# A change to a kernel

A Trainium2 kernel in Tile for eight cores. Each change is traced through the code before it is run; then its result is given, and at the end why.

## The inputs

From the reference program:

~~~python
D_MODEL = 1024
BATCH = 1
SEQ = 512
DEPTH = 1
PLE_DIM = 256
N_HEADS = 8
HEAD_DIM = 64
N_KV_HEADS = 2
HEADS_PER_GROUP = N_HEADS // N_KV_HEADS
L_CMP = 32
D_STRIDE = 16
CMP_HIDDEN = 256
L_SLC = 64
N_SEL = 16
WINDOW = 512
Q_BLOCK = 128
N_BUCKETS = 32
MAX_EXACT = N_BUCKETS // 2
MAX_DISTANCE = 128
D_CONV = D_MODEL // 2
CONV_WIDTH = 31
D_FF = 2816
FFN_CONV_WIDTH = 3
EPS = 1e-6
NEG = -1e30
FORCE = 1e4
N_CONV_IN = 2 * D_CONV
N_Q = N_HEADS * HEAD_DIM
N_KV = 6 * N_KV_HEADS * HEAD_DIM
N_NSA_GATE = 3 * N_HEADS
N_MERGE = 2 * D_MODEL
N_IN = N_CONV_IN + N_Q + N_KV + N_NSA_GATE + N_MERGE
kernel_name = "hybrid_conformer_nsa_gated_block"
_first_inputs = setup_float32
_narrow_inputs = setup_float32
~~~

The reference program's inputs, by name, type and shape, before any split over the cores:

~~~text
x: bfloat16 [1, 512, 1024]
p: bfloat16 [1, 1, 512, 256]
rel_bias: bfloat16 [32, 8]
norm_mix: bfloat16 [1, 1024]
w_in: bfloat16 [1, 1024, 4376]
conv_dw_w: bfloat16 [1, 31, 512]
conv_dw_b: bfloat16 [1, 512]
conv_ln_g: bfloat16 [1, 512]
conv_ln_b: bfloat16 [1, 512]
w_conv_out: bfloat16 [1, 512, 1024]
cmp_pe_k: bfloat16 [1, 32, 64]
cmp_pe_v: bfloat16 [1, 32, 64]
w_ck1: bfloat16 [1, 2048, 256]
w_ck2: bfloat16 [1, 256, 64]
w_cv1: bfloat16 [1, 2048, 256]
w_cv2: bfloat16 [1, 256, 64]
w_attn_out: bfloat16 [1, 512, 1024]
w_out: bfloat16 [1, 1024, 1024]
norm_ffn: bfloat16 [1, 1024]
w_up: bfloat16 [1, 1024, 5632]
ffn_dw_w: bfloat16 [1, 3, 5632]
ffn_dw_b: bfloat16 [1, 5632]
w_down: bfloat16 [1, 2816, 1024]
norm_ple: bfloat16 [1, 1024]
w_ple_gate: bfloat16 [1, 1024, 1024]
w_ple: bfloat16 [1, 256, 1024]
norm_final: bfloat16 [1024]
~~~

## The kernel

This version passes the check below. Parts that the changes do not touch are left out, as marked.

~~~python
import numpy as np
import ml_dtypes
from concourse import mybir
import concourse.bass as bass
BF = mybir.dt.bfloat16
F32 = mybir.dt.float32
FR = mybir.dt.float32r
ALU = mybir.AluOpType
ACTF = mybir.ActivationFunctionType
AX = mybir.AxisListType
GROUPS = [list(range(8))]
W8 = ("core_a", "core_b", "hbm")
W4 = ("core_b", "hbm")
EPS = 1e-6
def input_shard_spec():
    return {
        "p": (None, None, W8, None),
        "rel_bias": (None, W8),
        "conv_dw_w": (None, None, W8),
        "conv_dw_b": (None, W8),
        "conv_ln_g": (None, W8),
        "conv_ln_b": (None, W8),
# ... lines 23 to 41 left out
def kernel(tc, ins, outs):
# ... lines 43 to 54 left out
    c_gm = nc.inline_tensor(gm)
    MULT, ADD, SUB, MAX, POW = ALU.mult, ALU.add, ALU.subtract, ALU.max, ALU.pow
    V, A, P, T, S = nc.vector, nc.scalar, nc.gpsimd, nc.tensor, nc.sync
    def stt(out, in0, s, in1, op0, op1, eng=None, **kw):
        return (eng or V).scalar_tensor_tensor(out=out, in0=in0, scalar=s, in1=in1, op0=op0, op1=op1, **kw)
    def ts(out, in0, s1, s2=None, op0=MULT, op1=None, eng=None):
        if s2 is None:
            return (eng or V).tensor_scalar(out=out, in0=in0, scalar1=s1, scalar2=None, op0=op0)
        else:
            return (eng or V).tensor_scalar(out=out, in0=in0, scalar1=s1, scalar2=s2, op0=op0, op1=op1)
    def tt(out, in0, in1, op, eng=None):
        return (eng or V).tensor_tensor(out=out, in0=in0, in1=in1, op=op)
    with tc.sbuf_pool(name="sb", bufs=1) as pool, \
            tc.tile_pool(name="ps", bufs=1, space=bass.MemoryType.PSUM) as psp, \
            tc.tile_pool(name="dr", bufs=1, space=bass.MemoryType.DRAM) as drp:
        def sb(shape, dt, name, tag=None):
            return pool.tile(shape, dt, name=name, tag=tag or name)
        def pg(shape, dt, name):
            return psp.tile(shape, dt, name=name, tag="g", bufs=7)
        wps = psp.tile([128, 512], F32, name="wps", tag="w", bufs=1)
        def warm(lhs, rhs, n):
            for _ in range(n):
                T.matmul(wps[0:lhs.shape[1], 0:rhs.shape[1]], lhs, rhs, start=True, stop=True)
        def gate(dma, inst):
            tc.add_manual_dep(dma.ins, inst.ins.name, mybir.DependencyInfo(mybir.DependencyClass.Sync, mybir.DependencyReason.DATA), reason="pace bulk loads")
        def send(sem, dst, src, pattern):
            kw = {"repeat": pattern} if "S" not in pattern.split("->")[0] else {"rearrange": pattern}
            n = cc.remote_dma_broadcast_einops(dst, src, remote_sem=cc.sems[sem], **kw)
            cc.wait_inc(cc.sems[sem], n, acquire=[dst])
        AG, A2A = "R p f -> S p R f", "R p S f -> S p R f"
        mats = sb([128, 448], BF, "mats")
        eye = mats[:, 0:128]
        eye2 = mats[:, 128:192]
        rev = mats[:, 320:448]
# ... lines 89 to 92 left out
        st3 = sb([32, 2, 64], BF, "st3")
        st4 = sb([8, 384], BF, "st4")
        hot = sb([33, 1040], BF, "hot")
        relc = sb([33, 1], BF, "relc")
        gmt = sb([128, 2], F32, "gmt")
        order = tc.manual_schedule()
        order.__enter__()
# ... lines 100 to 102 left out
        A.dma_start(out=mats[:], in_=c_mat[:, :])
        A.dma_start(out=st1[:], in_=ins["norm_mix"][0].rearrange("(k p) -> k p", p=128))
        nc.scalar.preload_act_table_set("exp_and_others")
        for i in range(2):
            S.dma_start(out=xr[:, i, :], in_=x[0, 128 * i:128 * i + 128, :])
        S.dma_start(out=relc[0:32, :], in_=ins["rel_bias"][:, :])
        S.dma_start(out=hot[:], in_=c_hot[:, :])
        for i in range(2, 4):
            S.dma_start(out=xr[:, i, :], in_=x[0, 128 * i:128 * i + 128, :])
        warm(wz[:, 0:128], wz[:], 7)
        pid = nc.partition_id()
        gid = pid // 4
        o64 = gid * 64
        wi = ins["w_in"][0].rearrange("(k p) c -> p k c", p=128)
        zp_cm = tc.sbuf_pool(name="zp", bufs=1)
        zp = zp_cm.__enter__()
        def zt(shape, dt, name, tag=None):
            return zp.tile(shape, dt, name=name, tag=tag or name)
        r_kk = zt([128, 8, 2, 64], BF, "r_kk")
        r_q = zt([128, 8, 68], BF, "r_q")
        r_v = zt([128, 8, 2, 64], BF, "r_v")
        r_a = zt([128, 8, 2, 64], BF, "r_a")
        r_u = zt([128, 8, 2, 64], BF, "r_u")
        r_m = zt([128, 8, 256], BF, "r_m")
        r_c1 = zt([128, 32, 64], BF, "r_c1")
        r_c2 = zt([64, 2, 64], BF, "r_c2")
        w_kk = zt([128, 8, 2, 64], FR, "w_kk")
        w_q = zt([128, 8, 68], FR, "w_q")
        w_v = zt([128, 8, 2, 64], FR, "w_v")
        w_a = zt([128, 8, 2, 64], FR, "w_a")
        w_u = zt([128, 8, 2, 64], FR, "w_u")
        w_m = zt([128, 8, 256], FR, "w_m")
        wc1 = zt([128, 32, 64], FR, "wc1")
        wc2 = zt([64, 2, 64], FR, "wc2")
        xT = zt([128, 8, 512], FR, "xT")
        blk = zt([128, 32, 32], FR, "blk")
        for j in range(2):
            S.dma_start(out=r_kk[:, :, j, :], in_=wi[:, :, bass.ds(o64 + (1792 + 256 * j), 64)])
        S.dma_start(out=r_q[:, :, 0:64], in_=wi[:, :, bass.ds(pid * 64 + 1024, 64)])
        S.dma_start(out=r_q[:, :, 64:68], in_=wi[:, :, bass.ds(pid * 3 + 2304, 4)])
        for j in range(2):
            S.dma_start(out=r_a[:, :, j, :], in_=wi[:, :, bass.ds(o64 + (1536 + 128 * j), 64)])
        for j in range(2):
            S.dma_start(out=r_v[:, :, j, :], in_=wi[:, :, bass.ds(o64 + (1920 + 256 * j), 64)])
        P.dma_start(out=st2[0:31, :], in_=ins["conv_dw_w"][0])
        P.dma_start(out=st2[31:32, :], in_=ins["conv_dw_b"][:, :])
        P.dma_start(out=st2[32:33, :], in_=ins["conv_ln_g"][:, :])
        P.dma_start(out=st2[33:34, :], in_=ins["conv_ln_b"][:, :])
        P.dma_start(out=brow[:], in_=ins["conv_dw_b"][:, :])
        P.dma_start(out=st3[:, 0, :], in_=ins["cmp_pe_k"][0])
        P.dma_start(out=st3[:, 1, :], in_=ins["cmp_pe_v"][0])
        xo = sb([128, 512], BF, "xo")
        pr = sb([64, 256], BF, "pr")
# ... lines 156 to 159 left out
        gl = sb([128, 512], BF, "gl")
        ones = sb([128, 128], FR, "ones")
        onesf = sb([128, 128], F32, "onesf")
        onesb = sb([1, 128], BF, "onesb")
        mhalf = sb([128, 4], F32, "mhalf")
        A2 = sb([128, 544], BF, "A2")
        rowv = sb([1, 1040], BF, "rowv")
        scr = drp.tile([1, 1040], BF, name="scr")
        tb = sb([128, 912], BF, "tb")
        gcol = sb([128, 8], F32, "gcol")
        ss = sb([128, 4], F32, "ss")
        junk = sb([128, 1024], BF, "junk", tag="shA")
        junk2 = sb([128, 1024], BF, "junk2", tag="shB")
        rst = sb([128, 4], F32, "rst")
        dg = sb([128, 4, 128], FR, "dg")
        eye4 = sb([4, 4], FR, "eye4")
        RB = sb([128, 512], F32, "RB")
        pe = sb([128, 32], F32, "pe")
        cw = sb([128, 34], F32, "cw")
        wv = sb([128, 16], BF, "wv")
        lng = sb([128, 2], F32, "lng")
        D = sb([128, 16, 64], BF, "D")
        kk = sb([128, 512], FR, "kk")
        qq = sb([128, 512], FR, "qq")
        za = sb([128, 512], FR, "za")
        vT = sb([128, 512], BF, "vT")
        vv = sb([128, 4, 128], BF, "vv")
        gT = sb([4, 512], FR, "gT")
        gt = sb([128, 4, 4], F32, "gt")
        hx = sb([64, 2, 32], F32, "hx")
        h2 = sb([64, 2, 32], F32, "h2")
        hg = sb([64, 2, 32], FR, "hg")
        ck = sb([64, 96], FR, "ck")
        cka = sb([64, 8, 96], FR, "cka")
        stl = sb([128, 8], F32, "stl")
        sta = sb([128, 8, 8], F32, "sta")
        gid_e = sb([64, 2, 64], FR, "gid_e")
        kc = sb([64, 32], FR, "kc")
        vc = sb([32, 64], BF, "vc")
        cm = sb([128, 4], F32, "cm")
        csum = sb([128, 4], F32, "csum")
        Pc = sb([128, 4, 32], BF, "Pc")
        rc = sb([128, 4], F32, "rc")
        cmask = sb([128, 1], F32, "cmask")
        PcT = sb([32, 4, 128], BF, "PcT")
        mga = sb([128, 8, 2, 64], BF, "mga")
        sred = sb([128, 8], F32, "sred")
# ... lines 207 to 211 left out
        PR = [sb([128, 2, 128 * i + 128], BF, "PR%d" % i) for i in range(4)]
# ... lines 213 to 216 left out
        dgs = sb([128, 4, 3, 128], BF, "dgs")
# ... lines 218 to 225 left out
        V.memset(mhalf[:], -0.5)
        V.memset(wv[:], 0.0)
        V.memset(blk[:, :, 31:32].bitcast(F32), 0.0)
        V.memset(ck[:].bitcast(F32), 0.0)
        V.memset(st4[:, 352:384], 0.0)
        V.memset(cmask[:], 1.0)
        V.memset(A2[:], 0.0)
        V.tensor_copy(ones[:], onesf[:])
        V.tensor_copy(foldr[:], mats[:, 192:320])
        V.tensor_copy(eye4[:], eye[0:4, 0:4])
        P.affine_select(out=cmask[:], in_=cmask[:], compare_op=ALU.is_ge, fill=0.0, base=-31, pattern=[[0, 1]], channel_multiplier=1)
        def sq(i, eng):
            if eng is A:
                A.activation(junk[:], xr[:, i, :], ACTF.Square, accum_out=ss[:, i:i + 1])
            else:
                stt(junk2[:], xr[:, i, :], 1.0, xr[:, i, :], MULT, MULT, accum_out=ss[:, i:i + 1])
        sq(0, A)
        pt = pg([128, 8], BF, "ptg")
        T.transpose(pt[:], st1[:], eye[0:8, 0:8])
        V.tensor_copy(gcol[:], pt[:])
        def xt(h, k2):
            pt = pg([128, 2, 256], BF, "ptx")
            for j in range(2):
                for i in range(2):
                    T.transpose(pt[:, j, 128 * i:128 * i + 128], xr[:, 2 * h + i, 128 * (2 * k2 + j):128 * (2 * k2 + j) + 128], eye)
            for j in range(2):
                k = 2 * k2 + j
                if j == 0:
                    ts(xT[:, k, 256 * h:256 * h + 256], pt[:, j], gcol[:, k:k + 1])
                else:
                    A.activation(xT[:, k, 256 * h:256 * h + 256], pt[:, j], ACTF.Copy, scale=gcol[:, k:k + 1])
        for k2 in range(4):
            xt(0, k2)
        pbs = []
        for o, n in ((0, 512), (512, 512), (1024, 16)):
            ps = pg([1, 512], F32, "pbias")
            T.matmul(ps[:, 0:n], relc[:], hot[:, o:o + n], start=True, stop=True)
            pbs.append((ps, o, n))
        for b_, (ps, o, n) in enumerate(pbs):
            (A.copy if b_ != 1 else V.tensor_copy)(rowv[:, o:o + n], ps[:, 0:n])
        P.tensor_copy(w_kk[:, 0:4], r_kk[:, 0:4])
        P.dma_start(out=scr[:, :], in_=rowv[:])
        for k2 in range(4):
            xt(1, k2)
        V.tensor_copy(w_kk[:, 4:8], r_kk[:, 4:8])
        sq(1, V)
        sq(2, A)
        sq(3, A)
        P.tensor_copy(w_q[:], r_q[:])
        P.tensor_copy(w_a[:], r_a[:])
        ts(rst[:], ss[:], 1.0 / 1024, EPS, MULT, ADD)
        tt(rst[:], rst[:], mhalf[:], POW, eng=P)
        sf = scr[:, :]
        P.dma_start(out=tb[:], in_=bass.AP(sf.tensor, sf.offset, [[1, 128], [1, 912]]))
        for j in range(2):
            S.dma_start(out=r_u[:, :, j, :], in_=wi[:, :, bass.ds(pid * 64 + 512 * j, 64)])
        S.dma_start(out=r_c1[0:64, :, :], in_=ins["w_ck1"][0].rearrange("(l d) h -> d l h", d=64))
        S.dma_start(out=r_c1[64:128, :, :], in_=ins["w_cv1"][0].rearrange("(l d) h -> d l h", d=64))
        S.dma_start(out=r_c2[:, 0, :], in_=ins["w_ck2"][0])
        S.dma_start(out=r_c2[:, 1, :], in_=ins["w_cv2"][0])
        S.dma_start(out=gmt[:], in_=c_gm[bass.ds(pid, 1), :].broadcast_to([128, 2]))
        P.tensor_copy(w_v[:], r_v[:])
        def zmm(wk, name, m=128):
            ps = pg([128, 512], F32, name)
            for k in range(8):
                T.matmul(ps[0:m, :], wk(k), xT[:, k, :], start=k == 0, stop=k == 7)
            return ps
        def fl(w):
            return lambda k: w[:, k].rearrange("p j c -> p (j c)")
        zkk = zmm(fl(w_kk), "zkk")
        pt = pg([64, 34], BF, "ptc")
        T.transpose(pt[:], st2[:], eye[0:34, 0:34])
        V.tensor_copy(cw[0:64, :], pt[:])
        V.tensor_copy(cw[64:128, :], pt[:])
        ts(wv[0:64, :], cw[0:64, 0:31:2], 0.5)
        ts(wv[64:128, 1:16], cw[64:128, 1:31:2], 0.5)
        ts(lng[:], cw[:, 32:34], 0.5)
        pt = pg([128, 32], BF, "ptp")
        T.transpose(pt[:], st3[:].rearrange("l j d -> l (j d)"), eye[0:32, 0:32])
        V.tensor_copy(pe[:], pt[:])
        zq = pg([128, 512], F32, "zq")
        for k in range(8):
            g_q = T.matmul(zq[0:68, :], w_q[:, k], xT[:, k, :], start=k == 0, stop=k == 7)
        for i in range(4):
            ts(dg[:, i, :], eye, rst[:, i:i + 1])
        zza = pg([128, 512], F32, "zza")
        prb = pg([128, 512], F32, "prb")
        for k in range(8):
            if k == 1:
                for i in range(4):
                    g_w = T.matmul(prb[:, 128 * i:128 * i + 128], ones[:], dg[:, i, :], start=True, stop=True)
            T.matmul(zza[:], fl(w_a)(k), xT[:, k, :], start=k == 0, stop=k == 7)
        A.copy(RB[:], prb[:])
        def bulk(g, out, in_):
            gate(S.dma_start(out=out, in_=in_), g)
        bulk(g_q, out=r_m[:], in_=wi[:, :, bass.ds(pid * 256 + 2328, 256)])
        for b_, nm_ in ((0, "w_conv_out"), (64, "w_attn_out")):
            for q in range(4):
                bulk(g_w, out=wca[b_:b_ + 64, 2 * q:2 * q + 2, :], in_=ins[nm_][0].rearrange("(r p) c -> p r c", p=64)[:, 2 * q:2 * q + 2, :])
        def ld_out(g, q):
            bulk(g, out=wout[:, 2 * q:2 * q + 2, :], in_=ins["w_out"][0].rearrange("(k p) c -> p k c", p=128)[:, 2 * q:2 * q + 2, :])
        ld_out(g_w, 0)
        ld_out(g_w, 1)
        for h in range(2):
            bulk(g_w, out=xo[64 * h:64 * h + 64, :], in_=x[0, bass.ds(pid * 64, 64), 512 * h:512 * h + 512])
        bulk(g_w, out=pr[:], in_=ins["p"][0, 0])
        for nm_, t in (("norm_ffn", gf), ("norm_ple", gp), ("norm_final", gl)):
            src = ins[nm_]
            for h in range(2):
                v = src[0:1, 512 * h:512 * h + 512] if nm_ != "norm_final" else src[512 * h:512 * h + 512].unsqueeze(0)
                bulk(g_w, out=t[64 * h:64 * h + 64, :], in_=v.broadcast_to([64, 512]))
        for gv in range(2):
            bulk(g_w, out=st4[3 * gv:3 * gv + 3, 0:352], in_=ins["ffn_dw_w"][0][:, bass.ds(pid * 352 + 2816 * gv, 352)])
            bulk(g_w, out=st4[6 + gv:7 + gv, 0:352], in_=ins["ffn_dw_b"][:, bass.ds(pid * 352 + 2816 * gv, 352)])
        P.tensor_copy(w_u[:], r_u[:])
        tt(kk[:], zkk[:], RB[:], MULT)
        stt(qq[0:64, :], zq[0:64, :], 0.125, RB[0:64, :], MULT, MULT)
        A.copy(qq[64:128, :], qq[0:64, :])
        tt(gT[:], zq[64:68, :], RB[64:68, :], MULT)
        zzv = zmm(fl(w_v), "zzv")
        P.tensor_copy(wc1[:, 0:16], r_c1[:, 0:16])
        tt(za[:], zza[:], RB[:], MULT)
        zav = za[:].rearrange("p (c l) -> p c l", l=16)
        P.tensor_copy(wc1[:, 16:32], r_c1[:, 16:32])
        for q in range(2):
            tt(blk[:, 16 * q:16 * q + 16, 0:31], zav[:, q:q + 31, :].rearrange("p c l -> p l c"),
               pe[:, 16 * q:16 * q + 16].unsqueeze(2).to_broadcast([128, 16, 31]), ADD, eng=(V, P)[q])
        P.tensor_copy(wc2[:], r_c2[:])
        tt(D[:], eye2.unsqueeze(1).to_broadcast([128, 16, 64]), wv[:].unsqueeze(2).to_broadcast([128, 16, 64]), MULT, eng=P)
        sps = {}
        def scores(i):
            n = 128 * (i + 1)
            sp = [pg([128, 512], F32, "sps%d" % b) for b in range(2)]
            sps[i] = sp
            for b in range(2):
                T.matmul(sp[b][:, 0:n], qq[64 * b:64 * b + 64, 128 * i:128 * i + 128], kk[64 * b:64 * b + 64, 0:n], start=True, stop=False)
            for b in range(2):
                T.matmul(sp[b][:, 0:n], rev, tb[:, 384 - 128 * i:384 - 128 * i + n], start=False, stop=True)
        def softmax(i):
            n = 128 * (i + 1)
            for b in range(2):
                V.tensor_reduce(out=nm[:, i, b:b + 1], in_=sps[i][b][:, 0:n], axis=AX.X, op=MAX, negate=True)
                A.activation(PR[i][:, b, 0:n], sps[i][b][:, 0:n], ACTF.Exp, bias=nm[:, i, b:b + 1], accum_out=sm[:, i, b:b + 1])
        def scales(i):
            V.reciprocal(rs[:, i, :], sm[:, i, :])
            tt(rs[:, i, :], rs[:, i, :], gt[:, i, 1:3], MULT)
            for b in range(2):
                ts(dgs[:, i, b, :], eye, rs[:, i, b:b + 1])
        def transp(i):
            n = 128 * (i + 1)
            pts = PTs[i]
            for b in range(2):
                ps = pg([128, 512], F32, "pPT")
                for j in range(i + 1):
                    T.matmul(ps[:, 128 * j:128 * j + 128], PR[i][:, b, 128 * j:128 * j + 128], dgs[:, i, b, :], start=True, stop=True)
                if b == 0 and i > 1:
                    V.tensor_copy(pts[:, b, 0:n], ps[:, 0:n])
                else:
                    A.copy(pts[:, b, 0:n], ps[:, 0:n])
        def values(i):
            for b in range(2):
                for j in range(i + 1):
                    T.matmul(po[i // 2][64:128, i % 2, :], vv[:, j, 64 * b:64 * b + 64], PTs[i][:, b, 128 * j:128 * j + 128], start=i % 2 == 0 and b == 0 and j == 0, stop=False)
        def mergegate(j, ps=None):
            ps = ps or zmm(lambda k: w_m[:, k, 128 * j:128 * j + 128], "zm%d" % j)
            tmp = sb([128, 512], F32, "mtmp%d" % j, tag="sh" + "CD"[j])
            tt(tmp[:], ps[:], RB[:], MULT)
            A.activation(mgt[:, :, j, :], tmp[:].rearrange("p (s f) -> p s f", s=8), ACTF.Tanh, scale=0.5)
            send(3 + j, mga[:, :, j, :], mgt[:, :, j, :], A2A)
        scores(0)
        softmax(0)
        pgt = pg([128, 4, 4], F32, "pgt")
        for i in range(4):
            T.matmul(pgt[:, i, :], gT[:, 128 * i:128 * i + 128], eye4[:], start=True, stop=True)
        A.activation(gt[:], pgt[:], ACTF.Tanh, scale=0.5)
        zzu = zmm(fl(w_u), "zu")
        tt(vT[:], zzv[:], RB[:], MULT)
        ts(gt[:], gt[:], 0.5, 0.5, MULT, ADD)
        scales(0)
        pvt = pg([128, 4, 128], BF, "pvt")
        for i in range(4):
            T.transpose(pvt[:, i, :], vT[:, 128 * i:128 * i + 128], eye)
        uz = sb([128, 512], F32, "uz", tag="shA")
        tu = sb([64, 512], F32, "tu", tag="shB")
        tt(uz[:], zzu[:], RB[:], MULT)
        A.activation(tu[:], uz[64:128, :], ACTF.Tanh, scale=0.5)
        scores(1)
        softmax(1)
        stt(A2[0:64, 32:544], tu[:], 1.0, uz[0:64, :], ADD, MULT)
        P.tensor_copy(w_m[:, :, 0:128], r_m[:, :, 0:128])
        P.tensor_copy(A2[64:128, 33:544], A2[0:64, 32:543])
        scores(2)
        softmax(2)
        A.copy(vv[:], pvt[:])
        P.tensor_copy(w_m[:, :, 128:256], r_m[:, :, 128:256])
        for j in range(2):
            ts(gid_e[:, j, :], eye[0:64, 0:64], gmt[0:64, j:j + 1], eng=P)
        scales(1)
        ph = [pg([64, 32], F32, "ph%d" % j) for j in range(2)]
        for l in range(32):
            for j in range(2):
                T.matmul(ph[j][:], wc1[64 * j:64 * j + 64, l, :], blk[64 * j:64 * j + 64, l, :], start=l == 0, stop=l == 31)
        pcv = pg([128, 4, 64], F32, "pcv")
        def conv(i):
            T.matmul(pcv[:, i, :], onesb[:], brow[:], start=True, stop=False)
            for m in range(16):
                T.matmul(pcv[:, i, :], A2[:, 2 + 2 * m + 128 * i:2 + 2 * m + 128 * i + 128], D[:, m, :], start=False, stop=m == 15)
        for i in range(3):
            conv(i)
        for j in range(2):
            V.tensor_copy(hx[:, j, :], ph[j][:])
        tt(h2[:], hx[:], hx[:], MULT)
        ts(h2[:], h2[:], 0.044715, 1.0, MULT, ADD)
        tt(h2[:], h2[:], hx[:], MULT)
        A.activation(h2[:], h2[:], ACTF.Tanh, scale=0.7978845608028654)
        scales(2)
        stt(hg[:], h2[:], 1.0, hx[:], ADD, MULT)
        pk = pg([64, 96], F32, "pk")
        T.matmul(pk[:, 0:32], wc2[:, 0, :], hg[:, 0, :], start=True, stop=True)
        T.matmul(pk[0:32, 32:96], hg[:, 1, :], wc2[:, 1, :], start=True, stop=True)
        A.copy(ck[:, 0:32], pk[:, 0:32])
        A.copy(ck[0:32, 32:96], pk[0:32, 32:96])
        send(0, cka[:], ck[:], AG)
        conv(3)
        sqt = sb([128, 4, 64], F32, "sqt", tag="shC")
        V.tensor_reduce(out=stl[:, 0:4], in_=pcv[:], axis=AX.X, op=ADD)
        A.activation(sqt[:], pcv[:], ACTF.Square)
        V.tensor_reduce(out=stl[:, 4:8], in_=sqt[:], axis=AX.X, op=ADD)
        send(1, sta[:], stl[:], AG)
        transp(0)
        transp(1)
        scores(3)
        softmax(3)
        transp(2)
        mgt = sb([128, 8, 2, 64], BF, "mgt", tag="hot")
        po = [pg([128, 2, 128], F32, "po%d" % j) for j in range(2)]
        values(0)
        values(1)
        pk2 = pg([64, 96], F32, "pk2")
        for r in range(8):
            g_bulk = T.matmul(pk2[:], gid_e[:, r // 4, :], cka[:, r, :], start=r == 0, stop=r == 7)
        ld_out(g_bulk, 2)
        ld_out(g_bulk, 3)
        wpl = sb([128, 2, 1024], BF, "wpl", tag="xr")
        bulk(g_bulk, out=wpl[:], in_=ins["w_ple"][0].rearrange("(k p) c -> p k c", p=128))
        V.tensor_copy(kc[:], pk2[:, 0:32])
        V.tensor_copy(vc[:], pk2[0:32, 32:96])
        V.tensor_reduce(out=sred[:], in_=sta[:].rearrange("p r f -> p f r"), axis=AX.X, op=ADD)
        ts(sred[:], sred[:], 1.0 / 512)
        tt(lv[:], sred[:, 0:4], sred[:, 0:4], MULT)
        stt(lv[:], sred[:, 4:8], EPS, lv[:], ADD, SUB)
        tt(lv[:], lv[:], mhalf[:], POW, eng=P)
        values(2)
        scales(3)
        pcb = pg([128, 4, 32], F32, "pcb")
        for i in range(4):
            T.matmul(pcb[:, i, :], qq[0:64, 128 * i:128 * i + 128], kc[:], start=True, stop=False)
            T.matmul(pcb[:, i, :], rev, tb[:, 415 - 128 * i:415 - 128 * i + 497:16], start=False, stop=True)
        V.tensor_reduce(out=cm[:], in_=pcb[:], axis=AX.X, op=MAX, negate=True)
        for i in range(4):
            A.activation(Pc[:, i, :], pcb[:, i, :], ACTF.Exp, bias=cm[:, i:i + 1], accum_out=csum[:, i:i + 1])
        transp(3)
        stt(nmu[:], sred[:, 0:4], -1.0, lv[:], MULT, MULT)
        for i in range(4):
            A.activation(cn[:, i, :], pcv[:, i, :], ACTF.Identity, scale=lv[:, i:i + 1], bias=nmu[:, i:i + 1])
        zm0 = zmm(lambda k: w_m[:, k, 0:128], "zm0")
        V.reciprocal(rc[:], csum[:])
        tt(rc[:], rc[:], gt[:, :, 0], MULT)
        tt(rc[:, 0:1], rc[:, 0:1], cmask[:], MULT)
        for i in (2, 3):
            ts(dgs[:, i, 2, :], eye, rc[:, i:i + 1], eng=P)
        values(3)
        pcn = [pg([64, 2, 128], BF, "pcn%d" % j) for j in range(2)]
        for i in range(4):
            T.transpose(pcn[i // 2][:, i % 2, :], cn[:, i, :], eye)
        ppc = [pg([32, 2, 128], F32, "pPc%d" % j) for j in range(2)]
        for i in range(4):
            if i < 2:
                ts(dgs[:, i, 2, :], eye, rc[:, i:i + 1])
            T.matmul(ppc[i // 2][:, i % 2, :], Pc[:, i, :], dgs[:, i, 2, :], start=True, stop=True)
        mergegate(0, zm0)
        ld = sb([64, 2, 256], F32, "ld", tag="shA")
        th = sb([64, 2, 256], F32, "th", tag="shB")
        for h in range(2):
            A.activation(th[:, h], pcn[h][:].rearrange("p i r -> p (i r)"), ACTF.Tanh, scale=lng[0:64, 0:1], bias=lng[0:64, 1:2])
            ts(ld[:, 1 - h], pcn[1 - h][:].rearrange("p i r -> p (i r)"), lng[0:64, 0:1], lng[0:64, 1:2], MULT, ADD)
        V.tensor_copy(PcT[:, 0:2], ppc[0][:])
        A.copy(PcT[:, 2:4], ppc[1][:])
        for i in range(4):
            T.matmul(po[i // 2][64:128, i % 2, :], vc[:], PcT[:, i, :], start=False, stop=i % 2 == 1)
        for h in range(2):
            stt(ao[0:64, 256 * h:256 * h + 256], th[:, h], 1.0, ld[:, h], ADD, MULT)
        A.copy(ao[64:128, 256:512], po[1][64:128].rearrange("p i r -> p (i r)"))
        V.tensor_copy(ao[64:128, 0:256], po[0][64:128].rearrange("p i r -> p (i r)"))
        send(2, aoa[:], ao[:].rearrange("p (s f) -> p s f", s=8), A2A)
        mergegate(1)
        y0 = sb([128, 8, 64], F32, "y0", tag="shC")
        y1 = sb([128, 8, 64], F32, "y1", tag="shD")
# ... lines 524 to 532 left out
        for h in range(2):
            d = slice(4 * h, 4 * h + 4)
            stt(y1[:, d], mga[:, 2 * h:2 * h + 2].rearrange("p r j f -> p (r j) f"), 1.0, yc[h][:], ADD, MULT)
            stt(y0[:, d], mga[:, 4 + 2 * h:6 + 2 * h].rearrange("p r j f -> p (r j) f"), 1.0, ya[h][:], ADD, MULT)
            g_up = tt(yT[:, d], y1[:, d], y0[:, d], ADD)
        def rowmm(lhs, w, nk, name, kmap=lambda k: k):
            ps = pg([128, 512], F32, name)
            for k in range(nk):
                for h in range(2):
                    T.matmul(ps[64 * h:64 * h + 64, :], lhs[:, k, :], w[:, kmap(k), 512 * h:512 * h + 512], start=k == 0, stop=k == nk - 1)
            return ps
        x1 = sb([128, 512], F32, "x1")
        px = [pg([128, 256], F32, "px1") for _ in range(2)]
        for n in range(2):
            for k in range(8):
                for h in range(2):
                    T.matmul(px[n][64 * h:64 * h + 64, :], yT[:, k, :], wout[:, k, 512 * h + 256 * n:512 * h + 256 * n + 256], start=k == 0, stop=k == 7)
        zp_cm.__exit__(None, None, None)
        with tc.sbuf_pool(name="fp", bufs=1, reuse_waits="tile") as fp:
            def ft(shape, dt, name, tag=None):
                return fp.tile(shape, dt, name=name, tag=tag or name)
# ... lines 554 to 561 left out
            def rstd(xt, name):
                s2 = ft([128, 2], FR, name + "s")
                with nc.allow_low_precision(reason="sums of squares feed a float32r matmul"):
                    for h in range(2):
                        A.activation(jk[:, 256 * h:256 * h + 256], xt[:, 256 * h:256 * h + 256], ACTF.Square, accum_out=s2[:, h:h + 1])
                return rfin(s2, name)
            def rfin(s2, name):
                ps = pg([128, 1], F32, name + "p")
                for h in range(2):
                    T.matmul(ps[:], foldr[:], s2[:, h:h + 1], start=h == 0, stop=h == 1)
                rr = ft([128, 1], F32, name + "r")
                ts(rr[:], ps[:], EPS, op0=ADD)
                tt(rr[:], rr[:], mhalf[:, 0:1], POW, eng=P)
                return rr
# ... lines 576 to 620 left out
            def upmm(ps, t, gv, q):
                m = 128 if t < 2 else 96
                for k in range(4):
                    T.matmul(ps[0:m, :], wup[:, kmap[4 * q + k], 352 * gv + 128 * t:352 * gv + 128 * t + m], hav[q][:, :, k, :], start=q == 0 and k == 0, stop=q == 1 and k == 3)
            def upevac(ps, t, gv):
                m = 128 if t < 2 else 96
                ac = ft([128, 512], F32, "ac%d%d" % (t, gv), tag="ac%d" % ((2 * t + gv) % 4))
                ev = A.activation(ac[0:m], ps[0:m], ACTF.Identity, bias=fw[0:m, t, 6 + gv:7 + gv], scale=fw[0:m, t, 3 * gv + 2:3 * gv + 3])
                stt(ac[0:m, 1:512], ps[0:m, 0:511], fw[0:m, t, 3 * gv + 1:3 * gv + 2], ac[0:m, 1:512], MULT, ADD)
                stt(ac[0:m, 2:512], ps[0:m, 0:510], fw[0:m, t, 3 * gv:3 * gv + 1], ac[0:m, 2:512], MULT, ADD)
                res[t, gv] = ac
                return ev
            def upact(t):
                m = 128 if t < 2 else 96
                A.activation(res[t, 0][0:m], res[t, 0][0:m], ACTF.Gelu_apprx_tanh)
                tt(act[0:m, t, :], res[t, 0][0:m], res[t, 1][0:m], MULT)
# ... lines 637 to 657 left out
            def dn01(q, u):
                pdt = pg([128, 2, 256], F32, "pdn")
                pd[q, u] = pdt
                for t in range(2):
                    for j in range(2):
                        s = 2 * u + j
                        for h in range(2):
                            T.matmul(pdt[64 * h:64 * h + 64, j, :], act[:, t, 64 * s:64 * s + 64], wdn[:, t, 512 * h + 256 * q:512 * h + 256 * q + 256],
                                     start=t == 0 and j == 0, stop=False)
            def dn2(q, u):
                for j in range(2):
                    s = 2 * u + j
                    for h in range(2):
                        T.matmul(pd[q, u][64 * h:64 * h + 64, j, :], act[0:96, 2, 64 * s:64 * s + 64], wdn[0:96, 2, 512 * h + 256 * q:512 * h + 256 * q + 256],
                                 start=False, stop=j == 1)
                (V.tensor_copy if u % 2 == 0 else A.copy)(ds_[q][:, 2 * u:2 * u + 2, :], pd[q, u][:])
# ... lines 674 to 688 left out
            def gatemm(q):
                for k in range(4 * q, 4 * q + 4):
                    for h in range(2):
                        T.matmul(pgl[64 * h:64 * h + 64, :], xnT[q][:, k % 4, :], wpg[:, kmap[k], 512 * h:512 * h + 512], start=k == 0, stop=k == 7)
# ... lines 693 to 735 left out
~~~

## The check

Each version is built for the chip and then run in the instruction-level simulator with its race detector on. The run must end, and the outputs must be finite and agree with the reference within bounds. A version can fail by a data race, a semaphore race, a deadlock, NaN or inf, wrong values, a read of memory that it has not written, or a refusal by the build. The simulator fills memory that was never written with NaN and refuses most reads of bytes that still belong to an earlier tile. Tile gives a tile its slot at its first write; tiles of one tag take their slots in the order in which the code first writes them, while other ready work may be reordered; a deadlock over slots is found when the kernel is built.

## Change 1, to the kernel above

~~~diff
--- before.py
+++ after.py
@@ -137,13 +137,18 @@
         xT = zt([128, 8, 512], FR, "xT")
         blk = zt([128, 32, 32], FR, "blk")
         for j in range(2):
+            S.dma_start(out=r_a[:, :, j, :], in_=wi[:, :, bass.ds(o64 + (1536 + 128 * j), 64)])
+        for j in range(2):
+            S.dma_start(out=r_u[:, :, j, :], in_=wi[:, :, bass.ds(pid * 64 + 512 * j, 64)])
+        for j in range(2):
             S.dma_start(out=r_kk[:, :, j, :], in_=wi[:, :, bass.ds(o64 + (1792 + 256 * j), 64)])
         S.dma_start(out=r_q[:, :, 0:64], in_=wi[:, :, bass.ds(pid * 64 + 1024, 64)])
         S.dma_start(out=r_q[:, :, 64:68], in_=wi[:, :, bass.ds(pid * 3 + 2304, 4)])
-        for j in range(2):
-            S.dma_start(out=r_a[:, :, j, :], in_=wi[:, :, bass.ds(o64 + (1536 + 128 * j), 64)])
-        for j in range(2):
-            S.dma_start(out=r_v[:, :, j, :], in_=wi[:, :, bass.ds(o64 + (1920 + 256 * j), 64)])
+        S.dma_start(out=r_c1[0:64, :, :], in_=ins["w_ck1"][0].rearrange("(l d) h -> d l h", d=64))
+        S.dma_start(out=r_c1[64:128, :, :], in_=ins["w_cv1"][0].rearrange("(l d) h -> d l h", d=64))
+        S.dma_start(out=r_c2[:, 0, :], in_=ins["w_ck2"][0])
+        S.dma_start(out=r_c2[:, 1, :], in_=ins["w_cv2"][0])
+        S.dma_start(out=gmt[:], in_=c_gm[bass.ds(pid, 1), :].broadcast_to([128, 2]))
         P.dma_start(out=st2[0:31, :], in_=ins["conv_dw_w"][0])
         P.dma_start(out=st2[31:32, :], in_=ins["conv_dw_b"][:, :])
         P.dma_start(out=st2[32:33, :], in_=ins["conv_ln_g"][:, :])
@@ -171,6 +176,7 @@
         junk = sb([128, 1024], BF, "junk", tag="shA")
         junk2 = sb([128, 1024], BF, "junk2", tag="shB")
         rst = sb([128, 4], F32, "rst")
+        rsth = sb([128, 4], F32, "rsth")
         dg = sb([128, 4, 128], FR, "dg")
         eye4 = sb([4, 4], FR, "eye4")
         RB = sb([128, 512], F32, "RB")
@@ -263,28 +269,22 @@
             pbs.append((ps, o, n))
         for b_, (ps, o, n) in enumerate(pbs):
             (A.copy if b_ != 1 else V.tensor_copy)(rowv[:, o:o + n], ps[:, 0:n])
-        P.tensor_copy(w_kk[:, 0:4], r_kk[:, 0:4])
+        P.tensor_copy(w_a[:, 0:4], r_a[:, 0:4])
         P.dma_start(out=scr[:, :], in_=rowv[:])
         for k2 in range(4):
             xt(1, k2)
-        V.tensor_copy(w_kk[:, 4:8], r_kk[:, 4:8])
+        V.tensor_copy(w_a[:, 4:8], r_a[:, 4:8])
         sq(1, V)
         sq(2, A)
         sq(3, A)
-        P.tensor_copy(w_q[:], r_q[:])
-        P.tensor_copy(w_a[:], r_a[:])
+        P.tensor_copy(w_u[:], r_u[:])
+        V.tensor_copy(w_kk[:], r_kk[:])
         ts(rst[:], ss[:], 1.0 / 1024, EPS, MULT, ADD)
         tt(rst[:], rst[:], mhalf[:], POW, eng=P)
         sf = scr[:, :]
         P.dma_start(out=tb[:], in_=bass.AP(sf.tensor, sf.offset, [[1, 128], [1, 912]]))
         for j in range(2):
-            S.dma_start(out=r_u[:, :, j, :], in_=wi[:, :, bass.ds(pid * 64 + 512 * j, 64)])
-        S.dma_start(out=r_c1[0:64, :, :], in_=ins["w_ck1"][0].rearrange("(l d) h -> d l h", d=64))
-        S.dma_start(out=r_c1[64:128, :, :], in_=ins["w_cv1"][0].rearrange("(l d) h -> d l h", d=64))
-        S.dma_start(out=r_c2[:, 0, :], in_=ins["w_ck2"][0])
-        S.dma_start(out=r_c2[:, 1, :], in_=ins["w_cv2"][0])
-        S.dma_start(out=gmt[:], in_=c_gm[bass.ds(pid, 1), :].broadcast_to([128, 2]))
-        P.tensor_copy(w_v[:], r_v[:])
+            S.dma_start(out=r_v[:, :, j, :], in_=wi[:, :, bass.ds(o64 + (1920 + 256 * j), 64)])
         def zmm(wk, name, m=128):
             ps = pg([128, 512], F32, name)
             for k in range(8):
@@ -292,33 +292,33 @@
             return ps
         def fl(w):
             return lambda k: w[:, k].rearrange("p j c -> p (j c)")
-        zkk = zmm(fl(w_kk), "zkk")
         pt = pg([64, 34], BF, "ptc")
         T.transpose(pt[:], st2[:], eye[0:34, 0:34])
+        pt2 = pg([128, 32], BF, "ptp")
+        T.transpose(pt2[:], st3[:].rearrange("l j d -> l (j d)"), eye[0:32, 0:32])
+        zza = zmm(fl(w_a), "zza")
         V.tensor_copy(cw[0:64, :], pt[:])
         V.tensor_copy(cw[64:128, :], pt[:])
         ts(wv[0:64, :], cw[0:64, 0:31:2], 0.5)
         ts(wv[64:128, 1:16], cw[64:128, 1:31:2], 0.5)
         ts(lng[:], cw[:, 32:34], 0.5)
-        pt = pg([128, 32], BF, "ptp")
-        T.transpose(pt[:], st3[:].rearrange("l j d -> l (j d)"), eye[0:32, 0:32])
-        V.tensor_copy(pe[:], pt[:])
-        zq = pg([128, 512], F32, "zq")
-        for k in range(8):
-            g_q = T.matmul(zq[0:68, :], w_q[:, k], xT[:, k, :], start=k == 0, stop=k == 7)
+        V.tensor_copy(pe[:], pt2[:])
+        zzu = zmm(fl(w_u), "zu")
         for i in range(4):
             ts(dg[:, i, :], eye, rst[:, i:i + 1])
-        zza = pg([128, 512], F32, "zza")
+        ts(rsth[:], rst[:], 0.5)
+        V.tensor_copy(w_q[:], r_q[:])
+        zkk = pg([128, 512], F32, "zkk")
         prb = pg([128, 512], F32, "prb")
         for k in range(8):
-            if k == 1:
+            if k == 3:
                 for i in range(4):
                     g_w = T.matmul(prb[:, 128 * i:128 * i + 128], ones[:], dg[:, i, :], start=True, stop=True)
-            T.matmul(zza[:], fl(w_a)(k), xT[:, k, :], start=k == 0, stop=k == 7)
+            T.matmul(zkk[:], fl(w_kk)(k), xT[:, k, :], start=k == 0, stop=k == 7)
         A.copy(RB[:], prb[:])
         def bulk(g, out, in_):
             gate(S.dma_start(out=out, in_=in_), g)
-        bulk(g_q, out=r_m[:], in_=wi[:, :, bass.ds(pid * 256 + 2328, 256)])
+        bulk(g_w, out=r_m[:], in_=wi[:, :, bass.ds(pid * 256 + 2328, 256)])
         for b_, nm_ in ((0, "w_conv_out"), (64, "w_attn_out")):
             for q in range(4):
                 bulk(g_w, out=wca[b_:b_ + 64, 2 * q:2 * q + 2, :], in_=ins[nm_][0].rearrange("(r p) c -> p r c", p=64)[:, 2 * q:2 * q + 2, :])
@@ -337,21 +337,36 @@
         for gv in range(2):
             bulk(g_w, out=st4[3 * gv:3 * gv + 3, 0:352], in_=ins["ffn_dw_w"][0][:, bass.ds(pid * 352 + 2816 * gv, 352)])
             bulk(g_w, out=st4[6 + gv:7 + gv, 0:352], in_=ins["ffn_dw_b"][:, bass.ds(pid * 352 + 2816 * gv, 352)])
-        P.tensor_copy(w_u[:], r_u[:])
-        tt(kk[:], zkk[:], RB[:], MULT)
-        stt(qq[0:64, :], zq[0:64, :], 0.125, RB[0:64, :], MULT, MULT)
-        A.copy(qq[64:128, :], qq[0:64, :])
-        tt(gT[:], zq[64:68, :], RB[64:68, :], MULT)
-        zzv = zmm(fl(w_v), "zzv")
         P.tensor_copy(wc1[:, 0:16], r_c1[:, 0:16])
+        zq = pg([128, 512], F32, "zq")
+        for k in range(8):
+            T.matmul(zq[0:68, :], w_q[:, k], xT[:, k, :], start=k == 0, stop=k == 7)
         tt(za[:], zza[:], RB[:], MULT)
         zav = za[:].rearrange("p (c l) -> p c l", l=16)
+        def blocks(l0, l1, eng):
+            tt(blk[:, l0:l1, 0:31], zav[:, l0 // 16:l0 // 16 + 31, l0 % 16:l0 % 16 + l1 - l0].rearrange("p c l -> p l c"),
+               pe[:, l0:l1].unsqueeze(2).to_broadcast([128, l1 - l0, 31]), ADD, eng=eng)
+        blocks(22, 32, P)
+        blocks(0, 16, V)
+        blocks(16, 22, V)
+        uz = sb([128, 512], F32, "uz", tag="shA")
+        tu = sb([64, 512], F32, "tu", tag="shB")
+        tt(uz[:], zzu[:], RB[:], MULT)
+        A.activation(tu[:], uz[64:128, :], ACTF.Tanh, scale=0.5)
+        P.tensor_copy(w_v[:], r_v[:])
         P.tensor_copy(wc1[:, 16:32], r_c1[:, 16:32])
-        for q in range(2):
-            tt(blk[:, 16 * q:16 * q + 16, 0:31], zav[:, q:q + 31, :].rearrange("p c l -> p l c"),
-               pe[:, 16 * q:16 * q + 16].unsqueeze(2).to_broadcast([128, 16, 31]), ADD, eng=(V, P)[q])
         P.tensor_copy(wc2[:], r_c2[:])
+        tt(kk[:], zkk[:], RB[:], MULT)
+        stt(A2[0:64, 32:544], tu[:], 1.0, uz[0:64, :], ADD, MULT)
+        P.tensor_copy(A2[64:128, 33:544], A2[0:64, 32:543])
         tt(D[:], eye2.unsqueeze(1).to_broadcast([128, 16, 64]), wv[:].unsqueeze(2).to_broadcast([128, 16, 64]), MULT, eng=P)
+        for h in range(2):
+            P.tensor_copy(w_m[:, :, 128 * h:128 * h + 128], r_m[:, :, 128 * h:128 * h + 128])
+        for j in range(2):
+            ts(gid_e[:, j, :], eye[0:64, 0:64], gmt[0:64, j:j + 1], eng=P)
+        stt(qq[0:64, :], zq[0:64, :], 0.125, RB[0:64, :], MULT, MULT)
+        A.copy(gT[:], zq[64:68, :])
+        A.copy(qq[64:128, :], qq[0:64, :])
         sps = {}
         def scores(i):
             n = 128 * (i + 1)
@@ -386,81 +401,85 @@
             for b in range(2):
                 for j in range(i + 1):
                     T.matmul(po[i // 2][64:128, i % 2, :], vv[:, j, 64 * b:64 * b + 64], PTs[i][:, b, 128 * j:128 * j + 128], start=i % 2 == 0 and b == 0 and j == 0, stop=False)
-        def mergegate(j, ps=None):
-            ps = ps or zmm(lambda k: w_m[:, k, 128 * j:128 * j + 128], "zm%d" % j)
+        zm = {}
+        def zmerge(j, k0, k1):
+            if k0 == 0:
+                zm[j] = pg([128, 512], F32, "zm%d" % j)
+            for k in range(k0, k1):
+                T.matmul(zm[j][:], w_m[:, k, 128 * j:128 * j + 128], xT[:, k, :], start=k == 0, stop=k == 7)
+        def mergegate(j):
+            ps = zm[j]
             tmp = sb([128, 512], F32, "mtmp%d" % j, tag="sh" + "CD"[j])
             tt(tmp[:], ps[:], RB[:], MULT)
             A.activation(mgt[:, :, j, :], tmp[:].rearrange("p (s f) -> p s f", s=8), ACTF.Tanh, scale=0.5)
             send(3 + j, mga[:, :, j, :], mgt[:, :, j, :], A2A)
+        ph = [pg([64, 32], F32, "ph%d" % j) for j in range(2)]
+        zzv = pg([128, 512], F32, "zzv")
+        def hidden(l0, l1):
+            for l in range(l0, l1):
+                for j in range(2):
+                    T.matmul(ph[j][:], wc1[64 * j:64 * j + 64, l, :], blk[64 * j:64 * j + 64, l, :], start=l == 0, stop=l == 31)
+        def vproj(k0, k1):
+            for k in range(k0, k1):
+                T.matmul(zzv[:], fl(w_v)(k), xT[:, k, :], start=k == 0, stop=k == 7)
+        pgt = pg([128, 4, 4], F32, "pgt")
+        vproj(0, 4)
+        hidden(0, 16)
         scores(0)
         softmax(0)
-        pgt = pg([128, 4, 4], F32, "pgt")
+        scores(1)
         for i in range(4):
             T.matmul(pgt[:, i, :], gT[:, 128 * i:128 * i + 128], eye4[:], start=True, stop=True)
-        A.activation(gt[:], pgt[:], ACTF.Tanh, scale=0.5)
-        zzu = zmm(fl(w_u), "zu")
-        tt(vT[:], zzv[:], RB[:], MULT)
+        for i in range(4):
+            A.activation(gt[:, i, :], pgt[:, i, :], ACTF.Tanh, scale=rsth[:, i:i + 1])
         ts(gt[:], gt[:], 0.5, 0.5, MULT, ADD)
+        softmax(1)
         scales(0)
-        pvt = pg([128, 4, 128], BF, "pvt")
-        for i in range(4):
-            T.transpose(pvt[:, i, :], vT[:, 128 * i:128 * i + 128], eye)
-        uz = sb([128, 512], F32, "uz", tag="shA")
-        tu = sb([64, 512], F32, "tu", tag="shB")
-        tt(uz[:], zzu[:], RB[:], MULT)
-        A.activation(tu[:], uz[64:128, :], ACTF.Tanh, scale=0.5)
-        scores(1)
-        softmax(1)
-        stt(A2[0:64, 32:544], tu[:], 1.0, uz[0:64, :], ADD, MULT)
-        P.tensor_copy(w_m[:, :, 0:128], r_m[:, :, 0:128])
-        P.tensor_copy(A2[64:128, 33:544], A2[0:64, 32:543])
+        vproj(4, 8)
+        hidden(16, 32)
         scores(2)
+        scales(1)
+        for j in range(2):
+            A.copy(hx[:, j, :], ph[j][:])
+        A.copy(vT[:], zzv[:])
+        tt(h2[:], hx[:], hx[:], MULT)
+        ts(h2[:], h2[:], 0.044715, 1.0, MULT, ADD)
+        tt(h2[:], h2[:], hx[:], MULT)
+        A.activation(h2[:], h2[:], ACTF.Tanh, scale=0.7978845608028654)
         softmax(2)
-        A.copy(vv[:], pvt[:])
-        P.tensor_copy(w_m[:, :, 128:256], r_m[:, :, 128:256])
-        for j in range(2):
-            ts(gid_e[:, j, :], eye[0:64, 0:64], gmt[0:64, j:j + 1], eng=P)
-        scales(1)
-        ph = [pg([64, 32], F32, "ph%d" % j) for j in range(2)]
-        for l in range(32):
-            for j in range(2):
-                T.matmul(ph[j][:], wc1[64 * j:64 * j + 64, l, :], blk[64 * j:64 * j + 64, l, :], start=l == 0, stop=l == 31)
+        stt(hg[:], h2[:], 1.0, hx[:], ADD, MULT)
         pcv = pg([128, 4, 64], F32, "pcv")
         def conv(i):
             T.matmul(pcv[:, i, :], onesb[:], brow[:], start=True, stop=False)
             for m in range(16):
                 T.matmul(pcv[:, i, :], A2[:, 2 + 2 * m + 128 * i:2 + 2 * m + 128 * i + 128], D[:, m, :], start=False, stop=m == 15)
-        for i in range(3):
-            conv(i)
-        for j in range(2):
-            V.tensor_copy(hx[:, j, :], ph[j][:])
-        tt(h2[:], hx[:], hx[:], MULT)
-        ts(h2[:], h2[:], 0.044715, 1.0, MULT, ADD)
-        tt(h2[:], h2[:], hx[:], MULT)
-        A.activation(h2[:], h2[:], ACTF.Tanh, scale=0.7978845608028654)
-        scales(2)
-        stt(hg[:], h2[:], 1.0, hx[:], ADD, MULT)
+        conv(0)
+        conv(1)
         pk = pg([64, 96], F32, "pk")
         T.matmul(pk[:, 0:32], wc2[:, 0, :], hg[:, 0, :], start=True, stop=True)
         T.matmul(pk[0:32, 32:96], hg[:, 1, :], wc2[:, 1, :], start=True, stop=True)
         A.copy(ck[:, 0:32], pk[:, 0:32])
         A.copy(ck[0:32, 32:96], pk[0:32, 32:96])
         send(0, cka[:], ck[:], AG)
+        pvt = pg([128, 4, 128], BF, "pvt")
+        for i in range(4):
+            T.transpose(pvt[:, i, :], vT[:, 128 * i:128 * i + 128], eye)
+        conv(2)
         conv(3)
+        scales(2)
         sqt = sb([128, 4, 64], F32, "sqt", tag="shC")
         V.tensor_reduce(out=stl[:, 0:4], in_=pcv[:], axis=AX.X, op=ADD)
         A.activation(sqt[:], pcv[:], ACTF.Square)
+        scores(3)
         V.tensor_reduce(out=stl[:, 4:8], in_=sqt[:], axis=AX.X, op=ADD)
         send(1, sta[:], stl[:], AG)
+        for i in range(4):
+            A.activation(vv[:, i, :], pvt[:, i, :], ACTF.Copy, scale=rst[:, i:i + 1])
+        softmax(3)
         transp(0)
         transp(1)
-        scores(3)
-        softmax(3)
-        transp(2)
         mgt = sb([128, 8, 2, 64], BF, "mgt", tag="hot")
         po = [pg([128, 2, 128], F32, "po%d" % j) for j in range(2)]
-        values(0)
-        values(1)
         pk2 = pg([64, 96], F32, "pk2")
         for r in range(8):
             g_bulk = T.matmul(pk2[:], gid_e[:, r // 4, :], cka[:, r, :], start=r == 0, stop=r == 7)
@@ -468,51 +487,53 @@
         ld_out(g_bulk, 3)
         wpl = sb([128, 2, 1024], BF, "wpl", tag="xr")
         bulk(g_bulk, out=wpl[:], in_=ins["w_ple"][0].rearrange("(k p) c -> p k c", p=128))
-        V.tensor_copy(kc[:], pk2[:, 0:32])
-        V.tensor_copy(vc[:], pk2[0:32, 32:96])
+        A.copy(kc[:], pk2[:, 0:32])
+        A.copy(vc[:], pk2[0:32, 32:96])
+        transp(2)
+        values(0)
+        values(1)
+        pcb = pg([128, 4, 32], F32, "pcb")
+        for i in range(4):
+            T.matmul(pcb[:, i, :], qq[0:64, 128 * i:128 * i + 128], kc[:], start=True, stop=False)
+            T.matmul(pcb[:, i, :], rev, tb[:, 415 - 128 * i:415 - 128 * i + 497:16], start=False, stop=True)
+        zmerge(0, 0, 8)
+        V.tensor_reduce(out=cm[:], in_=pcb[:], axis=AX.X, op=MAX, negate=True)
+        scales(3)
+        transp(3)
+        for i in range(4):
+            A.activation(Pc[:, i, :], pcb[:, i, :], ACTF.Exp, bias=cm[:, i:i + 1], accum_out=csum[:, i:i + 1])
         V.tensor_reduce(out=sred[:], in_=sta[:].rearrange("p r f -> p f r"), axis=AX.X, op=ADD)
         ts(sred[:], sred[:], 1.0 / 512)
         tt(lv[:], sred[:, 0:4], sred[:, 0:4], MULT)
         stt(lv[:], sred[:, 4:8], EPS, lv[:], ADD, SUB)
         tt(lv[:], lv[:], mhalf[:], POW, eng=P)
         values(2)
-        scales(3)
-        pcb = pg([128, 4, 32], F32, "pcb")
-        for i in range(4):
-            T.matmul(pcb[:, i, :], qq[0:64, 128 * i:128 * i + 128], kc[:], start=True, stop=False)
-            T.matmul(pcb[:, i, :], rev, tb[:, 415 - 128 * i:415 - 128 * i + 497:16], start=False, stop=True)
-        V.tensor_reduce(out=cm[:], in_=pcb[:], axis=AX.X, op=MAX, negate=True)
-        for i in range(4):
-            A.activation(Pc[:, i, :], pcb[:, i, :], ACTF.Exp, bias=cm[:, i:i + 1], accum_out=csum[:, i:i + 1])
-        transp(3)
+        zmerge(1, 0, 4)
+        mergegate(0)
+        values(3)
         stt(nmu[:], sred[:, 0:4], -1.0, lv[:], MULT, MULT)
         for i in range(4):
             A.activation(cn[:, i, :], pcv[:, i, :], ACTF.Identity, scale=lv[:, i:i + 1], bias=nmu[:, i:i + 1])
-        zm0 = zmm(lambda k: w_m[:, k, 0:128], "zm0")
         V.reciprocal(rc[:], csum[:])
         tt(rc[:], rc[:], gt[:, :, 0], MULT)
         tt(rc[:, 0:1], rc[:, 0:1], cmask[:], MULT)
-        for i in (2, 3):
-            ts(dgs[:, i, 2, :], eye, rc[:, i:i + 1], eng=P)
-        values(3)
+        ppc = [pg([32, 2, 128], F32, "pPc%d" % j) for j in range(2)]
+        for i in range(4):
+            ts(dgs[:, i, 2, :], eye, rc[:, i:i + 1])
+            T.matmul(ppc[i // 2][:, i % 2, :], Pc[:, i, :], dgs[:, i, 2, :], start=True, stop=True)
         pcn = [pg([64, 2, 128], BF, "pcn%d" % j) for j in range(2)]
         for i in range(4):
             T.transpose(pcn[i // 2][:, i % 2, :], cn[:, i, :], eye)
-        ppc = [pg([32, 2, 128], F32, "pPc%d" % j) for j in range(2)]
-        for i in range(4):
-            if i < 2:
-                ts(dgs[:, i, 2, :], eye, rc[:, i:i + 1])
-            T.matmul(ppc[i // 2][:, i % 2, :], Pc[:, i, :], dgs[:, i, 2, :], start=True, stop=True)
-        mergegate(0, zm0)
+        zmerge(1, 4, 8)
+        V.tensor_copy(PcT[:, 0:2], ppc[0][:])
+        A.copy(PcT[:, 2:4], ppc[1][:])
+        for i in range(4):
+            T.matmul(po[i // 2][64:128, i % 2, :], vc[:], PcT[:, i, :], start=False, stop=i % 2 == 1)
         ld = sb([64, 2, 256], F32, "ld", tag="shA")
         th = sb([64, 2, 256], F32, "th", tag="shB")
         for h in range(2):
             A.activation(th[:, h], pcn[h][:].rearrange("p i r -> p (i r)"), ACTF.Tanh, scale=lng[0:64, 0:1], bias=lng[0:64, 1:2])
             ts(ld[:, 1 - h], pcn[1 - h][:].rearrange("p i r -> p (i r)"), lng[0:64, 0:1], lng[0:64, 1:2], MULT, ADD)
-        V.tensor_copy(PcT[:, 0:2], ppc[0][:])
-        A.copy(PcT[:, 2:4], ppc[1][:])
-        for i in range(4):
-            T.matmul(po[i // 2][64:128, i % 2, :], vc[:], PcT[:, i, :], start=False, stop=i % 2 == 1)
         for h in range(2):
             stt(ao[0:64, 256 * h:256 * h + 256], th[:, h], 1.0, ld[:, h], ADD, MULT)
         A.copy(ao[64:128, 256:512], po[1][64:128].rearrange("p i r -> p (i r)"))
~~~

### Trace

1. Hunks in order.
 - S queue: `r_a` and `r_u` load first. `r_c1`, `r_c2`, `gmt` move up and `r_v` moves down.
 - New tile `rsth` [128,4] F32.
 - Casts: `w_a` is split between P and V, `w_u` goes on P, and `w_kk` and `w_q` go on V.
 - Projections: both small transposes come first (new name `pt2`), then `zza`, `zzu`, `zkk` with `prb` inside at k == 3, then `zq`. `g_q` is gone and `r_m` is gated by `g_w`.
 - `blocks` splits l into 22-32, 0-16 and 16-22. `uz`, `tu`, `A2`, `D`, `w_m`, `gid_e` move up. `gT` is copied without RB.
 - Merge matmuls go into `zmerge`. `hidden` and `vproj` are halved. `gt` takes scale `rsth`, and `vv` takes scale `rst`.
 - Tail: `kc`/`vc` move to A, `pcb` and `zmerge(0)` move earlier, `ppc` precedes `pcn`, and all `dgs[:, i, 2]` go on V.

2. Loads and casts. Does each cast follow its own load? `r_a`, `r_u`, `r_kk`, `r_q` are issued before any cast. `V.tensor_copy(w_q[:], r_q[:])` precedes the `zq` matmuls. `r_v` is issued before every `bulk` on S, and `P.tensor_copy(w_v[:], r_v[:])` precedes `vproj(0, 4)`. `w_a` is covered by 0:4 on P and 4:8 on V before `zza`. `w_m` is copied in halves after the bulk load of `r_m`. All are tracked tile accesses, so each cast waits for its DMA.

3. Can a gated DMA block the matmul that gates it? `g_w` needs `ones` and `dg`, hence `rst`. The matmuls before it need `w_a`, `w_u`, `w_kk`, whose DMAs precede the first `bulk` on S. No load queued behind the gate feeds it. The last printed use of `g_q` becomes `bulk(g_w, out=r_m[:], ...)`. Left-out lines could name `g_q`; nothing printed does.

4. `blk` indices.
 - `blocks(22, 32, P)`: `l0 // 16` = 1, c is 1:32, inner slice 6:16, so shape [128,10,31] with `pe[:, 22:32]`.
 - `blocks(0, 16, V)`: c 0:31, inner 0:16.
 - `blocks(16, 22, V)`: c 1:32, inner 0:6.
 The union is l = 0..31 exactly once, and column 31 still comes from the memset. For l = 22, c = 30 the token is 16*31+6 = 502, inside 512. P reads only `za` and `pe`, both SBUF, which respects the Trainium skill's PSUM page (GpSimd cannot touch PSUM).

5. Is the deferred normalisation equal in value? `gT` now holds raw z. `pgt[:, i, :]` has tokens 128i+p on partitions, and `rst[:, i]` is computed from `xr[:, i, :]`, the same tokens. `scale=rsth[:, i:i + 1]` therefore gives tanh(0.5·rst·z), matching the old 0.5 on z·RB. `rsth` is written by `ts(rsth[:], rst[:], 0.5)` before use. For v, `vT` is raw, and `vv[:, i, :]` is multiplied by `rst[:, i:i + 1]` after the transpose, again token on partition. RB is still applied to `za`, `uz`, `kk`, `qq` and the merge gates. Values agree up to rounding.

6. Operand legality. `A.copy(gT[:], zq[64:68, :])` reads PSUM partitions 64-67 and writes 0-3, the same placement as the removed V line. ScalarE may read PSUM. `A.activation(vv[:, i, :], pvt[:, i, :], ACTF.Copy, scale=...)` reads bf16 from PSUM, which that page allows at element alignment, and it writes SBUF. `qq` has one PSUM input. `A2`'s `stt` takes `tu[0:64]` and `uz[0:64]`, both starting in quadrant 0.

7. PSUM tag "g" has seven slots. Does any first write need a slot whose last reader is later in code? Live sets:
 - `ptc`, `ptp`, `zza`: 3. `ptc` and `ptp` are then read before `zzu`.
 - `zza`, `zzu`, `zkk`, `prb`: 4. RB frees `prb`. With `zq`: 4.
 - All of these are read by `za`, `uz`, `kk`, `qq`, `gT` before `zzv`.
 - `zzv`, `ph0`, `ph1`, two of scores(0): 5. `softmax(0)` frees two; scores(1) brings 5; `pgt` 6.
 - scores(2): `zzv`, `ph0`, `ph1` and two, 5. The `hx` and `vT` copies and `softmax(2)` free all.
 - `pcv`, `pk`, then `pvt`, then scores(3): `pcv`, `pvt` and two, 4.
 - `transp(0)`, `transp(1)`: at most `pcv` and two. Then `pk2`.

8. The tail slots are tighter.
 - After `kc`/`vc` free `pk2`: `transp(2)`, then `po0`, `pcb`, `zm0` give `pcv`, `po0`, `pcb`, `zm0` = 4. `transp(3)` adds two = 6, since `pcb`'s Exp readers come after it.
 - `values(2)` adds `po1`, with `pcb` and the pPT tiles already read: `pcv`, `po0`, `zm0`, `po1` = 4. `zm1` makes 5.
 - `mergegate(0)` frees `zm0`, and the `cn` activations free `pcv`.
 - `ppc0`, `ppc1`: `po0`, `po1`, `zm1` and two = 5. `pcn0`, `pcn1`: exactly 7.
 Is an eighth needed before a release? Next come `PcT`, which frees `ppc`; `th`/`ld`, which free `pcn`; `ao`, which frees `po`; and `mergegate(1)`, which frees `zm1`. No first write is printed between. It fits with zero spare.
 Would a strict rotation fail instead? The passing code keeps `pcv` live across more than seven later first writes (`pk`, eight pPT/scores tiles, `po0`, `pk2`), so slots come from the free pool.

9. Interleaved accumulation groups. `zzv` (k 0-3, then 4-7) is interrupted by `ph`, scores and `pgt`. `zm1` is interrupted by `values(3)`, `ppc` and `pcn`. `zkk` is interrupted by `prb`. Each is its own PSUM tile, hence its own bank, and the PSUM page limits a `first_mm` clear to that bank. Inside `po[i // 2]` the order stays values(0), values(1), then the `vc` matmuls, with one start per bank, so later columns find clear bits and overwrite. In `pcv`, `conv(i)` finishes each column group before the next start, so a cleared bit costs nothing.

10. Single-slot SBUF tags. shA runs `junk`, `uz`, `ld`: `sq(3, A)` precedes `uz`, and the `A2` `stt` precedes `ld`. shB runs `junk2`, `tu`, `th` likewise. shC runs `sqt`, `mtmp0`, `y0`: the second `stl` reduce precedes `mergegate(0)`. "hot" passes to `mgt`, first written in `mergegate(0)`, long after the bias matmuls. No first write stands before the last reader of its predecessor.

11. Ordering between data. `scales(0)` follows the two `gt` writes. `scales(2)` follows `softmax(2)`, and `scales(3)` precedes `transp(3)`. `A.copy(vc[:], ...)` precedes the `vc` matmuls. `dgs[:, i, 2, :]` is written just before its matmul. `sred` follows `send(1, ...)` and its wait. Sends stay 0, 1, 3, 2, 4 with unchanged semaphores, sources and destinations. On every core, what precedes `pk2`'s wait on `cka` is local work. No cyclic wait appears.

12. Space. `rsth` adds 16 bytes per partition before padding. The total cannot be formed from the printed lines.

13. Weighing. No fault is found. The riskiest access is `pcn1`'s first write with all seven slots taken. It closes on `mergegate(0)` and the `cn` activations standing before `ppc` in the code. The new scales close on `rst[:, i:i + 1]` matching token tile i. The remaining doubt is left-out lines naming `g_q` and unseen bounds. The forecast is a pass.

Verdict before the run: it passes the check (chance of passing: 85 in 100).

### Result

The version passed the check.

## Why change 1 passed

A near version read memory that it had not written, or went out of bounds:

~~~text
concourse.bass_interp.WorkerFailure: Worker process crashed during simulation: 1 (exit code 1), 2 (exit code 1), 3 (exit code 1), 4 (exit code 1), 5 (exit code 1), 6 (exit code 1), 7 (exit code 1), 8 (exit code 1)
Worker 1 raised RuntimeError: Attempt to read data for sbuf tensor r_m_152 (id: 22) accessed memory that's uninitialized
(The other workers' errors are in this exception's `raised`, and on stderr.)
~~~

From that version to this one (the hunks that bear on the fault; 2 others are left out):

~~~diff
--- before.py
+++ after.py
@@ -317,4 +317,25 @@
             T.matmul(zkk[:], fl(w_kk)(k), xT[:, k, :], start=k == 0, stop=k == 7)
         A.copy(RB[:], prb[:])
+        def bulk(g, out, in_):
+            gate(S.dma_start(out=out, in_=in_), g)
+        bulk(g_w, out=r_m[:], in_=wi[:, :, bass.ds(pid * 256 + 2328, 256)])
+        for b_, nm_ in ((0, "w_conv_out"), (64, "w_attn_out")):
+            for q in range(4):
+                bulk(g_w, out=wca[b_:b_ + 64, 2 * q:2 * q + 2, :], in_=ins[nm_][0].rearrange("(r p) c -> p r c", p=64)[:, 2 * q:2 * q + 2, :])
+        def ld_out(g, q):
+            bulk(g, out=wout[:, 2 * q:2 * q + 2, :], in_=ins["w_out"][0].rearrange("(k p) c -> p k c", p=128)[:, 2 * q:2 * q + 2, :])
+        ld_out(g_w, 0)
+        ld_out(g_w, 1)
+        for h in range(2):
+            bulk(g_w, out=xo[64 * h:64 * h + 64, :], in_=x[0, bass.ds(pid * 64, 64), 512 * h:512 * h + 512])
+        bulk(g_w, out=pr[:], in_=ins["p"][0, 0])
+        for nm_, t in (("norm_ffn", gf), ("norm_ple", gp), ("norm_final", gl)):
+            src = ins[nm_]
+            for h in range(2):
+                v = src[0:1, 512 * h:512 * h + 512] if nm_ != "norm_final" else src[512 * h:512 * h + 512].unsqueeze(0)
+                bulk(g_w, out=t[64 * h:64 * h + 64, :], in_=v.broadcast_to([64, 512]))
+        for gv in range(2):
+            bulk(g_w, out=st4[3 * gv:3 * gv + 3, 0:352], in_=ins["ffn_dw_w"][0][:, bass.ds(pid * 352 + 2816 * gv, 352)])
+            bulk(g_w, out=st4[6 + gv:7 + gv, 0:352], in_=ins["ffn_dw_b"][:, bass.ds(pid * 352 + 2816 * gv, 352)])
         P.tensor_copy(wc1[:, 0:16], r_c1[:, 0:16])
         zq = pg([128, 512], F32, "zq")
@@ -347,25 +368,4 @@
         A.copy(gT[:], zq[64:68, :])
         A.copy(qq[64:128, :], qq[0:64, :])
-        def bulk(g, out, in_):
-            gate(S.dma_start(out=out, in_=in_), g)
-        bulk(g_w, out=r_m[:], in_=wi[:, :, bass.ds(pid * 256 + 2328, 256)])
-        for b_, nm_ in ((0, "w_conv_out"), (64, "w_attn_out")):
-            for q in range(4):
-                bulk(g_w, out=wca[b_:b_ + 64, 2 * q:2 * q + 2, :], in_=ins[nm_][0].rearrange("(r p) c -> p r c", p=64)[:, 2 * q:2 * q + 2, :])
-        def ld_out(g, q):
-            bulk(g, out=wout[:, 2 * q:2 * q + 2, :], in_=ins["w_out"][0].rearrange("(k p) c -> p k c", p=128)[:, 2 * q:2 * q + 2, :])
-        ld_out(g_w, 0)
-        ld_out(g_w, 1)
-        for h in range(2):
-            bulk(g_w, out=xo[64 * h:64 * h + 64, :], in_=x[0, bass.ds(pid * 64, 64), 512 * h:512 * h + 512])
-        bulk(g_w, out=pr[:], in_=ins["p"][0, 0])
-        for nm_, t in (("norm_ffn", gf), ("norm_ple", gp), ("norm_final", gl)):
-            src = ins[nm_]
-            for h in range(2):
-                v = src[0:1, 512 * h:512 * h + 512] if nm_ != "norm_final" else src[512 * h:512 * h + 512].unsqueeze(0)
-                bulk(g_w, out=t[64 * h:64 * h + 64, :], in_=v.broadcast_to([64, 512]))
-        for gv in range(2):
-            bulk(g_w, out=st4[3 * gv:3 * gv + 3, 0:352], in_=ins["ffn_dw_w"][0][:, bass.ds(pid * 352 + 2816 * gv, 352)])
-            bulk(g_w, out=st4[6 + gv:7 + gv, 0:352], in_=ins["ffn_dw_b"][:, bass.ds(pid * 352 + 2816 * gv, 352)])
         sps = {}
         def scores(i):
~~~

The easiest place to break is the cast of `r_m`. The change hoists `P.tensor_copy(w_m[:, :, 128 * h:128 * h + 128], r_m[:, :, 128 * h:128 * h + 128])` far forward, ahead of `sps = {}`. Tile derives a read-after-write wait only from a write traced earlier, so the cast needs `bulk(g_w, out=r_m[:], ...)` above it in the code. Here the bulk block stands right after `A.copy(RB[:], prb[:])`, before the first `P.tensor_copy(wc1[:, 0:16], r_c1[:, 0:16])` and the `w_m` loop.

In the near version the bulk block stands below `A.copy(qq[64:128, :], qq[0:64, :])`, just before `sps = {}`. The `w_m` loop, which is not in the hunks shown, is by this version's text above that point, so the cast is traced before the load. Its message names exactly that tile: "sbuf tensor r_m_152 ... accessed memory that's uninitialized". The two hunks left out are given as not bearing on the fault.

The rule comes from the code's order and the message: the tile read must follow its write in program text.

On a chip. No chip run of this version is shown, and a pass in the simulator leaves that open.

The trace in hindsight. The forecast was right. Step 2 decided it: "`w_m` is copied in halves after the bulk load of `r_m`" is the fact the near version breaks.

Step 1 lists `D` among the tiles that move up, which is false: the diff keeps the line that writes `D` in place as context.

Step 8's count holds: its seven tiles are `po0`, `po1`, `zm1`, two `ppc`, two `pcn`. But step 13's "`mergegate(0)` and the `cn` activations standing before `ppc`" names the slot limit as the riskiest access; the riskiest was the hoisted `r_m` read.

Step 10's "No first write stands before the last reader" covers shA, shB, shC and hot only; shD and `xr` were not tested.

The pass settles the doubts over unseen `g_q` uses and space. Step 8's free-pool reading was an inference.

To carry over. When casts are hoisted past a block of loads in Tile code, check for each cast that the DMA writing its source still stands above it in the text, because a load written later gives the read nothing to wait for.
